# A change to a kernel

A Trainium2 kernel in raw Bass. Each change is traced through the code before it is run; then its result is given, and at the end why.

## The inputs

From the reference program:

~~~python
D_MODEL = 1024
BATCH = 1
SEQ = 512
DEPTH = 1
DEC_BATCH = 8
DEC_SEQ = 1
PAST_LEN = 2048
PAGE_SIZE = 128
MLA_HEADS = 16
Q_LORA = 384
KV_LORA = 256
NOPE_DIM = 64
ROPE_DIM = 32
V_DIM = 64
ROPE_THETA = 10000.0
Q_BLOCK = 128
SM_SCALE = 1.0 / math.sqrt(NOPE_DIM + ROPE_DIM)
SSM_EXPAND = 2
D_INNER = SSM_EXPAND * D_MODEL
SSM_HEAD_DIM = 64
SSM_HEADS = D_INNER // SSM_HEAD_DIM
SSM_GROUPS = 8
HEADS_PER_GROUP = SSM_HEADS // SSM_GROUPS
D_STATE = 128
CONV_W = 4
CONV_DIM = D_INNER + 2 * SSM_GROUPS * D_STATE
SSD_CHUNK = 128
D_FF = 4 * D_MODEL
EPS = 1e-6
IN_SPLITS = (Q_LORA, KV_LORA, ROPE_DIM, D_INNER, CONV_DIM, SSM_HEADS, D_MODEL, D_MODEL)
D_IN_PROJ = sum(IN_SPLITS)
kernel_name = "hybrid_mla_ssd_gated_decode_step"
~~~

The reference program's inputs, by name, type and shape:

~~~text
x_prompt: float32 [1, 512, 1024]
x_sample: float32 [8, 1, 1024]
cache_kv_latent: float32 [1, 160, 128, 256]
cache_k_rope: float32 [1, 160, 128, 32]
state_ssm: float32 [1, 8, 32, 64, 128]
state_conv: float32 [1, 8, 3, 4096]
page_table: int32 [8, 16]
w_in: float32 [1, 1024, 8896]
g_pre_mix: float32 [1, 1024]
g_q: float32 [1, 384]
w_uq: float32 [1, 384, 16, 96]
g_kv: float32 [1, 256]
w_uk: float32 [1, 256, 16, 64]
w_uv: float32 [1, 256, 16, 64]
w_conv: float32 [1, 4, 4096]
b_conv: float32 [1, 4096]
dt_bias: float32 [1, 32]
a_log: float32 [1, 32]
d_skip: float32 [1, 32]
g_ssm: float32 [1, 2048]
w_br_attn: float32 [1, 1024, 1024]
w_br_ssm: float32 [1, 2048, 1024]
w_out: float32 [1, 1024, 1024]
g_post_mix: float32 [1, 1024]
g_pre_mlp: float32 [1, 1024]
w_up: float32 [1, 1024, 4096]
w_down: float32 [1, 4096, 1024]
g_post_mlp: float32 [1, 1024]
~~~

## The kernel

This version passes the check below. Parts that the changes do not touch are left out, as marked.

~~~python
import numpy as np
import concourse.bass as bass
from concourse import mybir
from contextlib import ExitStack
F32 = mybir.dt.float32
F32R = mybir.dt.float32r
I32 = mybir.dt.int32
ALU = mybir.AluOpType
ACT = mybir.ActivationFunctionType
AX = mybir.AxisListType
P = 128
D_MODEL, SEQ, NB = 1024, 512, 8
T = SEQ + NB
HALF = T // 2
PAST, PAGE = 2048, 128
HEADS, Q_LORA, KV_LORA, NOPE, ROPE, V_DIM = 16, 384, 256, 64, 32, 64
# ... lines 17 to 21 left out
SM_SCALE = 1.0 / float(np.sqrt(NOPE + ROPE))
NEG = -1e30
CHUNK = 128
NCH = SEQ // CHUNK
KT = D_MODEL // P
TOKT = 65
N_PHYS = 160
PAGES = PAST // PAGE
RAWW = 3 + SEQ + 4 * NB
# ... lines 31 to 33 left out
HEAD_LIN = ["uq0", "uq1", "uk", "uv", "ql", "bB"]
TAIL_LIN = ["bc"] + [f"s{m}" for m in range(8)]
FIRST_LIN = IN_LIN
STEADY_LIN = HEAD_LIN + ["x0", "sA0", "x1", "bC", "sA1", "b", "sA2", "c", "sA3", "z0", "z1"] + TAIL_LIN
LAST_LIN = HEAD_LIN + ["sA0", "bC", "sA1", "sA2", "sA3"] + TAIL_LIN
FIRST_CH = IN_LIN
STEADY_CH = ["UQ", "UKV"] + IN_LIN + ["SA", "SB"]
# ... lines 41 to 47 stand in the diff
LIN_E = LIN_OV + 1
LIN_F = LIN_E + KT
LIN_N = LIN_F + KT
LIN_G = LIN_N + 2
LIN_H = LIN_G + 8 * 12
CH_C = len(PRE_CH)
CH_D = CH_C + len(FIRST_CH) + 7 * len(STEADY_CH) + len(LAST_CH)
CH_OV = CH_D + 2 * NB
# ... lines 56 to 63 left out
        self.index, self.slot, self.turn = index, slot, turn
    def next(self):
        return Place(self.index + 1, 1 - self.slot, self.turn + self.slot)
def fixed(n):
    return Place(n, n % 2, n // 2)
def looped(base, per, i, k):
    return Place(i * per + (base + k), (base + k) % 2, i * (per // 2) + (base + k) // 2)
# ... lines 71 to 81 left out
class Chain:
    def __init__(self, eng, sem):
        self.eng, self.sem, self.base, self.local, self.i, self.per = eng, sem, 0, 0, 0, 0
    def link(self, ins):
        self.local += 1
        ins.then_inc(self.sem, 1)
        self.eng.wait_ge(self.sem, self.i * self.per + (self.base + self.local))
    def enter(self, i, per):
        self.base += self.local
        self.local, self.i, self.per = 0, i, per
    def leave(self, trips):
        assert self.local == self.per, f"links per iteration: {self.local}, stated {self.per}"
        self.base += trips * self.per
        self.local, self.i, self.per = 0, 0, 0
SMALL = {}
ARENA = 16708
SEMAPHORES = """w_loaded0 w_loaded1 w_split w_used w_hi_done dve_chain act_chain lin_done lin_free
    x_in0 x_in1 x_in2 x_in3 consts_in ones_set pe_gate sp_gate act_gate exp_alog sq_x stat_done rstd_diag norm_val norm_hi act_ready
    dt_raw kpe_ready lat_sq sp_ln cs_ready rows_tr rows_ready kv_val kv_out kpe_out arena_free
    hist_in conv_out raw_act conv_acc conv_tanh xc_ready qbd_hi_s q_ready k_act v_act
# ... lines 102 to 109 stand in the diff
    for name, n in (("gpre", 8), ("gq", 3), ("gkv", 2), ("gssm", 16), ("gpost", 8), ("gpremlp", 8),
                    ("gpostmlp", 8), ("dskip", 16), ("dtbias", 1), ("alog", 1), ("conv", 8 * 4 * 5)):
        SMALL[name] = (at, n)
        at += n
    return at
N_SMALL = _lay_small()
def build_layer(nc, d, o):
    ctx = ExitStack()
    with ctx:
        def sb(name, shape, dt=F32):
            return ctx.enter_context(nc.sbuf_tensor(name, shape, dt))
        def sem(name):
            return ctx.enter_context(nc.semaphore(name))
        w_stage = sb("w_stage", [P, 2, 1024])
        w_hi = sb("w_hi", [P, 2, 1024], F32R)
        w_lo = sb("w_lo", [P, 2, 1024], F32R)
# ... lines 126 to 136 left out
        ident = sb("ident", [P, P])
# ... lines 138 to 140 left out
        ones = sb("ones", [P, P])
        rows = sb("rows", [P, 2, NCH, SSM_HEADS])
        cs3 = sb("cs3", [SSM_HEADS, SEQ + 16])
        csm = sb("csm", [SSM_HEADS, HPG, CHUNK])
        sdm = sb("sdm", [SSM_HEADS, HPG, 16])
        sdec = sb("sdec", [P, 2, 16])
        dtx = sb("dtx", [P, 2, NB])
        ysum = sb("ysum", [P, NB])
        qlat = sb("qlat", [P, 2, NB, HEADS])
# ... lines 150 to 157 stand in the diff
        diag_flat = sb("diag", [P, T])
        diag = diag_flat[:, :].rearrange("p (c t) -> p c t", c=8)
# ... lines 160 to 167 stand in the diff
        def part(n, pat=None, **kw):
            v = arena[:, at[0]:at[0] + n]
            at[0] += n
            assert at[0] <= ARENA, at[0]
            return v.rearrange(pat, **kw) if pat else v
        x_sb = part(KT * T, "p (k t) -> p k t", k=KT)
        sq = part(KT * T, "p (k t) -> p k t", k=KT)
        lat = part(5 * T, "p (k t) -> p k t", k=5)
        dtw = part(5 * T, "p (k t) -> p k t", k=5)
        at[0] = 0
        raw = part(4 * RAWW, "p (k t) -> p k t", k=4)
        Kt = part(2 * T, "p (h t) -> p h t", h=2)
        xc = part(4 * CONVW, "p (k t) -> p k t", k=4)
# ... lines 181 to 190 left out
        rtmp = arena[:, at[0]:at[0] + T]
        Mt = part(512, "p (h l) -> p h l", h=HPG)
        Cx = part(512, "p (h l) -> p h l", h=HPG)
        xdt = part(256)
        xdte = part(256)
        Brow = part(128)
        V = part(512, "p (c v) -> p c v", c=NCH)
        Pq = part(1024, "p (u s) -> p u s", u=2)
        PT = part(512)
        sS = part(2048, "p (t b n) -> p t b n", t=2, b=NB)
        Qt = part(2 * T, "p (h t) -> p h t", h=2)
        at[0] = 0
        kT0 = part(PAGES * 256, "p (j c) -> p j c", j=PAGES)
# ... lines 204 to 214 stand in the diff
        mix = part(KT * T, "p (k t) -> p k t", k=KT)
        sq2 = part(KT * T, "p (k t) -> p k t", k=KT)
        relu = part(2 * T + 68)[:, 68:].rearrange("p (k t) -> p k t", k=2)
        sqsum = part(T, "p (k t) -> p k t", k=1)
        lin = ctx.enter_context(nc.psum_tensor("lin", [P, 2, 2, 512], F32))
        Pb = ctx.enter_context(nc.psum_tensor("Pb", [P, 4, 512], F32))
        def small_of(name, k=0):
            a, _ = SMALL[name]
            return small[:, bass.ds(k + a, 1)] if not isinstance(k, int) else small[:, a + k:a + k + 1]
        def lin_cols(pl, lo=0, hi=P):
            return lin[lo:hi, pl.slot, :, 0:HALF]
# ... lines 226 to 234 left out
        def repeat(ap2, n):
            p_, a_ = ap2.shape
            return ap2.rearrange("p (o a) -> p o a", o=1).to_broadcast([p_, n, a_])
        S = {n: sem(n) for n in SEMAPHORES}
        block = ctx.enter_context(nc.Block())
        @block.sync
        def _(sp):
# ... lines 242 to 245 left out
            def next_chunk(n, slot):
                sp.wait_ge(S["w_split"], n - 1)
# ... lines 248 to 262 left out
            def load_keys(b, odd, latents=range(PAGES), ropes=range(PAGES)):
                lo = 64 + 32 * odd
                for j in sorted(set(latents) | set(ropes)):
                    page = sp.value_load(pages[0:1, bass.ds(b * PAGES + j, 1)], min_val=0, max_val=N_PHYS - 1)
                    if j in latents:
                        sp.dma_start((kT0, kT1)[odd][:, j, :],
                                     d["cache"][bass.ds(page, 1), :, 0:256].rearrange("a p c -> p (a c)")
                                     ).then_inc(S[f"pg_k{odd}"], 16)
                    if j in ropes:
                        sp.dma_start(ropek[lo:lo + 32, j, :],
                                     d["rope"][bass.ds(page, 1), :, :].rearrange("a p c -> p (a c)")
                                     ).then_inc(S[f"pg_k{odd}"], 16)
# ... lines 275 to 286 left out
            sp.wait_ge(S["oa_ready"], KT)
# ... lines 288 to 290 left out
            for i in range(1, NB // 2):
                for odd in range(2):
                    sp.wait_ge(S["sc_done"], i * 2 + (odd - 1))
                    sp.sem_inc(S["sp_gate"], 1)
# ... lines 295 to 298 left out
            sp.wait_ge(S["lin_free"], LIN_OV)
# ... lines 300 to 307 left out
        def _(pool):
            def split(first, last):
                for i in range(0, (last - first) // 2):
                    for j in range(2):
                        slot = (first + j) % 2
                        pool.wait_ge(S["w_hi_done"], i * 2 + (first + j + 1))
                        pool.tensor_tensor(w_lo[:, slot, :], w_stage[:, slot, :], w_hi[:, slot, :].bitcast(F32),
                                           ALU.subtract).then_inc(S["w_split"], 1)
            split(0, CH_G)
            pool.wait_ge(S["n_stat"], 1)
            for k in range(KT):
# ... lines 319 to 321 left out
                else:
                    pool.wait_ge(S["x2_sum"], k)
                    pool.tensor_tensor(sqsum[:, 0, :], sqsum[:, 0, :], sq2[:, k, :], ALU.add).then_inc(S["x2_sum"], 1)
            split(CH_G, N_CHUNKS)
        @block.tensor
        def _(pe):
            def free_slot(pl):
                if not isinstance(pl.index, int) or pl.index >= 2:
                    pe.wait_ge(S["lin_free"], pl.index - 1)
# ... lines 331 to 355 stand in the diff
            def mid_rhs(a, n):
                return [(mid_hi[:, k, :], mid_lo[:, k, :]) for k in range(a, a + n)]
            def statistics(out, src, n):
                for c in range(8):
                    for k in range(n):
                        mm = pe.matmul(out[:, c:c + 1], src[:, k, TOKT * c:TOKT * (c + 1)], ones[:, 0:1],
                                       start=(k == 0), stop=(k == n - 1))
                return mm
            def broadcast_stat(pl):
                free_slot(pl)
                for hf in range(2):
                    mm = pe.matmul(lin[:, pl.slot, hf, 0:HALF], ones[0:TOKT, :], diag[0:TOKT, 4 * hf:4 * hf + 4, :],
                                   start=True, stop=True)
                mm.then_inc(S["lin_done"], 1)
            K8 = [k * P for k in range(KT)]
# ... lines 371 to 373 left out
            statistics(Pb[0:TOKT, 2, 0:8], sq, 2).then_inc(S["stat_done"], 1)
# ... lines 375 to 381 left out
            for c in range(NCH):
                tr = pe.transpose(Pb[:, 3, 128 + 32 * c:160 + 32 * c], dtw[0:32, 0, CHUNK * c:CHUNK * (c + 1)],
                                  ident[0:32, 0:32])
            tr.then_inc(S["rows_tr"], 1)
            pe.wait_ge(S["lat_sq"], 3)
            statistics(Pb[0:TOKT, 2, 8:16], sq[:, 0:3, :], 3).then_inc(S["stat_done"], 1)
            pe.wait_ge(S["lat_sq"], 5)
            statistics(Pb[0:TOKT, 0, 0:8], sq[:, 3:5, :], 2).then_inc(S["stat_done"], 1)
# ... lines 390 to 393 left out
            def group(i):
# ... lines 395 to 412 left out
                def transposes(u):
                    q, pb = u % 4, u % 2
                    pe.wait_ge(S["prob_ready"], g * 8 + (u + 1))
                    for j in range(q + 1):
                        tr = pe.transpose(Pb[:, 2, j * P:(j + 1) * P], Pq[:, pb, j * P:(j + 1) * P], ident[:, :])
                    tr.then_inc(S["pt_done"], 1)
                def values(u):
                    h, q, pb = u // 4, u % 4, u % 2
                    pe.wait_ge(S["pt_ready"], g * 8 + (u + 1))
                    for j in range(q + 1):
                        mm = pe.matmul(Pb[64 * h:64 * h + 64, pb, 0:P], V[:, j, 64 * h:64 * h + 64],
                                       PT[:, j * P:(j + 1) * P], start=(j == 0), stop=(j == q))
                    mm.then_inc(S["pv_done"], 1)
# ... lines 426 to 447 left out
                for h in range(2):
                    linear(c_lin(i, f"uq{h}"), c_chunk(i, "UQ"), [k * 256 + h * P for k in range(3)], mid_rhs(0, 3),
                           opens=(h == 0))
                ch = c_chunk(i, "UKV")
# ... lines 452 to 454 left out
                for c in range(NCH):
                    for k in range(2):
# ... lines 457 to 460 left out
                        for n, (x, w) in enumerate(((a, wh), (a, wl), (b, wh))):
                            mm = pe.matmul(lin[:, pl.slot, 0, c * P:(c + 1) * P], x, w,
                                           start=(k == 0 and n == 0), stop=(k == 1 and n == 2))
                mm.then_inc(S["lin_done"], 1)
                pl = c_lin(i, "ql")
                free_slot(pl)
                pe.wait_ge(S["lin_free"], c_lin(i, "uq1").index + 1)
                for k in range(2):
                    out = lin[:, pl.slot, 0, 16 * k:16 * k + 16]
                    for n, (w, r) in enumerate(((w_hi, qbd_hi), (w_hi, qbd_lo), (w_lo, qbd_hi))):
                        mm = pe.matmul(out, w[:, ch.slot, 256 + k * P:384 + k * P], r[:, :],
                                       start=(n == 0), stop=(n == 2))
                mm.then_inc(S["lin_done"], 1)
# ... lines 474 to 477 left out
                def on_all(name, k):
                    pl = c_lin(i, name)
                    free_slot(pl)
                    for b in range(NB):
                        mm = pe.matmul(lin[:, pl.slot, b // 4, (b % 4) * P:(b % 4 + 1) * P],
                                       xc[:, k, SAMP0 + 4 * b:SAMP0 + 4 * b + 1].to_broadcast([P, P]), ident[:, :],
                                       start=True, stop=True)
                    mm.then_inc(S["lin_done"], 1)
                on_all("bB", 2)
                pe.wait_ge(S["q_ready"], g * 2 + 2)
                pe.wait_ge(S["lin_free"], c_lin(i, "uv").index + 1)
# ... lines 489 to 511 left out
                statistics(Pb[0:TOKT, 2, 0:8], sqg, 2).then_inc(S["g_stat"], 1)
                pe.wait_ge(S["g_diag"], g + 1)
                broadcast_stat(c_lin(i, "bc"))
                for m in range(8):
                    linear(c_lin(i, f"s{m}"), c_chunk(i, "SA" if m < 4 else "SB"),
                           [(m % 4) * P, 512 + (m % 4) * P], mid_rhs(5, 2), opens=(m % 4 == 0),
                           rhs_ready=(S["g_ready"], g * 2) if m == 0 else None)
            group(0)
            for i in range(1, GROUPS):
# ... lines 521 to 578 stand in the diff
            for pr in range(8):
                ch = fixed(CH_OV + pr // 4)
                if pr % 4 == 0:
                    pe.wait_ge(S["w_split"], ch.index + 1)
                for k in range(2):
                    off = (pr % 4) * 256 + k * P
                    view = [x[:, k * P:(k + 1) * P].rearrange("p (b h) -> p b h", b=NB)[:, :, 2 * pr:2 * pr + 2]
                            for x in (olat_hi, olat_lo)]
                    for n, (w, r) in enumerate(((w_hi, view[0]), (w_hi, view[1]), (w_lo, view[0]))):
                        mm = pe.matmul(lin[:, pl.slot, 0, 16 * pr:16 * pr + 16], w[:, ch.slot, off:off + P], r,
                                       start=(k == 0 and n == 0), stop=(k == 1 and n == 2))
                        if pr % 4 == 0 and k == 0 and n == 0:
                            open_chunk(ch, mm)
            mm.then_inc(S["lin_done"], 1)
            pe.wait_ge(S["oa_ready"], KT)
            pe.wait_ge(S["ov_ready"], 2)
# ... lines 595 to 597 left out
            pe.wait_ge(S["mg_ready"], KT)
# ... lines 599 to 602 left out
            statistics(Pb[0:TOKT, 0, 0:8], sqsum, 1).then_inc(S["n_stat"], 1)
# ... lines 604 to 606 left out
            statistics(Pb[0:TOKT, 0, 8:16], sqsum, 1).then_inc(S["n_stat"], 1)
# ... lines 608 to 628 left out
            statistics(Pb[0:TOKT, 0, 0:8], sqsum, 1).then_inc(S["n_stat"], 1)
# ... lines 630 to 632 left out
        def _(act):
            chain = Chain(act, S["act_chain"])
            def done(pl):
                act.wait_ge(S["lin_done"], pl.index + 1)
            def round_chunk(ch):
                act.wait_ge(S[f"w_loaded{ch.slot}"], ch.turn * 16 + 16)
                if not (isinstance(ch.index, int) and ch.index < 2):
                    act.wait_ge(S["w_used"], ch.index - 1)
                act.activation(w_hi[:, ch.slot, :], w_stage[:, ch.slot, :], ACT.Copy).then_inc(S["w_hi_done"], 1)
# ... lines 642 to 646 left out
            act.activation(ahead[:, :], small_of("alog")[0:32, :], ACT.Exp).then_inc(S["exp_alog"], 1)
            round_chunk(fixed(0))
            for k in range(KT):
                act.wait_ge(S["norm_val"], k + 1)
                act.activation(act_hi[:, k, :], sq[:, k, :], ACT.Copy).then_inc(S["norm_hi"], 1)
            round_chunk(fixed(1))
            done(fixed(1))
            act.activation(cols(dtw[0:32, 0, :]), lin_cols(fixed(1), 0, 32), ACT.Identity,
                           bias=small_of("dtbias")[0:32, :]).then_inc(S["dt_raw"], 1)
# ... lines 656 to 674 left out
            def group(i):
# ... lines 676 to 733 left out
                def exponent(u):
                    q, pb = u % 4, u % 2
                    act.wait_ge(S["max_bias"], g * 8 + (u + 1))
                    act.activation(Pq[:, pb, 0:(q + 1) * P], Pb[:, pb, 0:(q + 1) * P], ACT.Exp,
                                   bias=sm[:, 2 + pb:3 + pb], scale=SM_SCALE, accum_out=sm[:, 4 + pb:5 + pb]
# ... lines 739 to 758 left out
                def weights_out(u):
                    q = u % 4
                    act.wait_ge(S["pt_done"], g * 8 + (u + 1))
                    act.activation(PT[:, 0:(q + 1) * P], Pb[:, 2, 0:(q + 1) * P], ACT.Copy).then_inc(S["pt_ready"], 1)
                def output_out(u):
                    h, q, pb = u // 4, u % 4, u % 2
                    act.wait_ge(S["pv_done"], g * 8 + (u + 1))
                    act.activation(at_g(o_attn[64 * h:64 * h + 64], g)[:, q * P:(q + 1) * P],
                                   Pb[64 * h:64 * h + 64, pb, 0:P], ACT.Copy).then_inc(S["o_ready"], 1)
                for c in range(NCH):
# ... lines 769 to 773 left out
                    act.activation(Brow[:, :], lin[:, pl.slot, 1, 256:384], ACT.Copy).then_inc(S["a_row"], 1)
# ... lines 775 to 778 left out
                    act.activation(seg[:, :, :], seg[:, :, :], ACT.Exp).then_inc(S["a_exp"], 1)
# ... lines 780 to 807 left out
                for t in range(2):
                    act.wait_ge(S["g_val"], g * 2 + (t + 1))
                    act.activation(mid_hi[:, 5 + t, :], yT[:, t, :], ACT.Copy).then_inc(S["g_hi"], 1)
# ... lines 811 to 820 left out
            def load_rows(b, first, last):
                for j in range(first, last):
                    page = act.value_load(pages[0:1, bass.ds(b * PAGES + j, 1)], min_val=0, max_val=N_PHYS - 1)
                    act.dma_start(kr[:, j, :], d["cache"][bass.ds(page, 1), :, 256:512].rearrange("a p c -> p (a c)")
                                  ).then_inc(S["pg_r"], 16)
            for k in range(KT):
                act.wait_ge(S["lin_done"], LIN_D)
                act.activation(mid_hi[:, k, 0:SEQ], o_attn[:, k, :], ACT.Copy).then_inc(S["oa_hi"], 1)
            act.wait_ge(S["groups_over"], 3)
            for n in ("st_out0", "st_out1", "state_out", "conv_out"):
                act.wait_ge(S[n], 16 * GROUPS)
            act.wait_ge(S["kpe_out"], 16)
            for j in range(PAGES // 2):
# ... lines 834 to 866 stand in the diff
            round_chunk(fixed(CH_E))
            done(fixed(LIN_OV))
            for h in range(2):
                src = lin[64 * h:64 * h + 64, LIN_OV % 2, 0, 0:128].rearrange("p (k b h) -> p k b h", k=8, h=2)
                act.activation(mid_hi[64 * h:64 * h + 64, :, SEQ:T], src[:, :, :, h], ACT.Copy).then_inc(S["ov_hi"], 1)
            for i in range(0, KT // 2):
                for j in range(2):
                    round_chunk(looped(CH_E, 2, i, j + 1))
                    act.wait_ge(S["mg_val"], i * 2 + (j + 1))
                    act.activation(at_g(act_hi, i * 2 + j), etmp[:, j, :], ACT.Copy).then_inc(S["mg_hi"], 1)
            for i in range(0, KT // 2):
                for j in range(2):
                    pl = looped(LIN_F, 2, i, j)
# ... lines 880 to 885 left out
            for k in range(KT):
                act.wait_ge(S["h_val"], k + 1)
                act.activation(act_hi[:, k, :], mix[:, k, :], ACT.Copy).then_inc(S["h_hi"], 1)
            def up(lin_at, ch_at, blk_slot):
                for j in range(4):
# ... lines 891 to 894 left out
                    act.wait_ge(S["lin_free"], pl.index + 1)
# ... lines 896 to 909 left out
            for k in range(KT):
                if k % 2 == 0 and k < 6:
                    round_chunk(fixed(ca + 9 + k // 2))
                act.wait_ge(S["lin_free"], LIN_H - KT + k + 1)
                act.activation(sq2[:, k, :], acc[:, k, :], ACT.Square).then_inc(S["acc_sq"], 1)
        @block.vector
        def _(dve):
            chain = Chain(dve, S["dve_chain"])
            link = chain.link
            def done(pl):
                dve.wait_ge(S["lin_done"], pl.index + 1)
# ... lines 921 to 931 left out
            def normed(n, src, gain, pl, val, hi_of, lo_of, s_val, s_hi, s_ready, base):
                done(pl)
                def low(k):
                    dve.wait_ge(s_hi, base + k + 1)
                    dve.tensor_tensor(lo_of(k), val(k), hi_of(k).bitcast(F32), ALU.subtract).then_inc(s_ready, 1)
                for k in range(n):
                    dve.scalar_tensor_tensor(cols(val(k)), cols(src(k)), gain(k), lin_cols(pl), ALU.mult, ALU.mult
                                             ).then_inc(s_val, 1)
                    if k:
                        low(k - 1)
                low(n - 1)
                dve.nop().then_inc(S["lin_free"], 1)
# ... lines 944 to 949 stand in the diff
                a, n = SMALL[name]
                link(dve.tensor_scalar(small[:, a:a + n], small[:, a:a + n], 0.5, None, ALU.mult))
            dve.wait_ge(S["exp_alog"], 1)
            link(dve.tensor_scalar(ahead[:, :], ahead[:, :], -1.0, None, ALU.mult))
            for k in range(1, 4):
                dve.wait_ge(S["sq_x"], k + 1)
                add = dve.tensor_tensor(sq[:, 0:2, :], sq[:, 0:2, :], sq[:, 2 * k:2 * k + 2, :], ALU.add)
                if k < 3:
                    link(add)
            add.then_inc(S["x_sum"], 1)
            dve.wait_ge(S["stat_done"], 1)
            inverse_rms(Pb[0:TOKT, 2, 0:8], 1.0 / D_MODEL, S["rstd_diag"])
# ... lines 962 to 964 left out
            def softplus():
# ... lines 966 to 978 left out
                for c in range(NCH):
                    last = dve.tensor_tensor_scan(cs3[:, CHUNK * c:CHUNK * (c + 1)], m_[:, 0:CHUNK],
                                                  u_[:, CHUNK * c:CHUNK * (c + 1)], 0.0, ALU.mult, ALU.add)
                last.then_inc(S["cs_ready"], 1)
# ... lines 983 to 988 left out
            dve.tensor_copy(kpe_s[64:96, :], Kt[64:96, 0, SEQ:T]).then_inc(S["lin_free"], 1)
            for k in range(5):
                done(fixed(2 + k))
                dve.wait_ge(S["lat_sq"], k + 1)
                dve.tensor_copy(cols(lat[:, k, :]), lin_cols(fixed(2 + k))).then_inc(S["lin_free"], 1)
# ... lines 994 to 1013 left out
            def group(i):
# ... lines 1015 to 1017 left out
                def raw_samples(k):
                    if has_in:
# ... lines 1020 to 1024 left out
                        dve.tensor_copy(raw[:, k, SAMP0 + 3:RAWW:4], lin[:, pl.slot, 1, HALF - NB:HALF]
                                        ).then_inc(S["lin_free"], 1)
# ... lines 1027 to 1139 left out
                dve.tensor_copy(cols(Kt[0:64, 1, :]), lin_cols(pl, 64, 128)).then_inc(S["lin_free"], 1)
# ... lines 1141 to 1164 left out
                for t in range(2):
                    link(dve.tensor_tensor(sT[:, :, :], bB, spread(dtx[:, t, :], STATE), ALU.mult))
                    dve.tensor_tensor(sS[:, t], sS[:, t], sT[:, :, :], ALU.add).then_inc(S["st_new"], 1)
                    dve.wait_ge(S["st_new"], g * 2 + (t + 1))
                dve.nop().then_inc(S["lin_free"], 1)
                raw_samples(0)
                row_max(0)
                def sample_y(t):
# ... lines 1173 to 1178 left out
                    if t == 1:
                        dve.nop().then_inc(S["lin_free"], 1)
# ... lines 1181 to 1218 left out
                dve.nop().then_inc(S["lin_free"], 1)
# ... lines 1220 to 1223 left out
                for m in range(8):
                    pl = c_lin(i, f"s{m}")
                    done(pl)
                    dve.tensor_tensor(cols(acc[:, m, :]), cols(acc[:, m, :]), lin_cols(pl), ALU.add
                                      ).then_inc(S["lin_free"], 1)
# ... lines 1229 to 1234 left out
            group(0)
            for i in range(1, GROUPS):
                group(i)
            group(GROUPS)
            dve.drain().then_inc(S["groups_over"], 1)
            for k in range(KT):
                dve.wait_ge(S["oa_hi"], k + 1)
# ... lines 1242 to 1302 stand in the diff
            for h in range(2):
                dve.wait_ge(S["ov_hi"], h + 1)
                src = lin[64 * h:64 * h + 64, LIN_OV % 2, 0, 0:128].rearrange("p (k b h) -> p k b h", k=8, h=2)
                dve.tensor_tensor(mid_lo[64 * h:64 * h + 64, :, SEQ:T], src[:, :, :, h],
                                  mid_hi[64 * h:64 * h + 64, :, SEQ:T].bitcast(F32), ALU.subtract
                                  ).then_inc(S["ov_ready"], 1)
            dve.wait_ge(S["ov_ready"], 2)
            dve.nop().then_inc(S["lin_free"], 1)
            for i in range(0, KT // 2):
                for j in range(2):
                    pl = looped(LIN_E, 2, i, j)
                    m = i * 2 + j
                    done(pl)
                    dve.scalar_tensor_tensor(cols(etmp[:, j, :]), cols(at_g(sga, m)), 1.0, lin_cols(pl),
                                             ALU.add, ALU.mult).then_inc(S["lin_free"], 1)
                    dve.wait_ge(S["lin_free"], pl.index + 1)
                    dve.tensor_tensor(etmp[:, j, :], etmp[:, j, :], at_g(acc, m), ALU.add).then_inc(S["mg_val"], 1)
                    dve.wait_ge(S["mg_hi"], i * 2 + (j + 1))
                    dve.tensor_tensor(at_g(act_lo, m), etmp[:, j, :], at_g(act_hi, m).bitcast(F32), ALU.subtract
                                      ).then_inc(S["mg_ready"], 1)
            dve.memset(acc[:, :, :], 0.0)
            link(dve.memset(sqsum[:, 0, :], 0.0))
            for i in range(0, KT // 2):
                for j in range(2):
                    pl = looped(LIN_F, 2, i, j)
                    dve.wait_ge(S["mix_sq"], i * 2 + (j + 1))
                    dve.tensor_copy(cols(at_g(mix, i * 2 + j)), lin_cols(pl)).then_inc(S["lin_free"], 1)
# ... lines 1330 to 1337 left out
            for k in range(KT):
                link(dve.scalar_tensor_tensor(cols(mix[:, k, :]), cols(mix[:, k, :]), small_of("gpost", k),
                                              lin_cols(pl), ALU.mult, ALU.mult))
                dve.tensor_tensor(x2[:, k, :], x2[:, k, :], mix[:, k, :], ALU.add).then_inc(S["x2_val"], 1)
            dve.nop().then_inc(S["lin_free"], 1)
# ... lines 1343 to 1346 left out
            def up(lin_at, blk_slot, blk):
                for j in range(4):
                    pl = lin_at(j)
                    dve.wait_ge(S["relu_a"], blk * 4 + (j + 1))
                    dve.tensor_tensor(cols(relu[:, j % 2, :]), lin_cols(pl), cols(relu[:, j % 2, :]), ALU.mult
                                      ).then_inc(S["lin_free"], 1)
# ... lines 1353 to 1364 left out
            def down(lin_at, last=False):
                for m in range(8):
                    pl = lin_at(m)
                    done(pl)
                    dve.tensor_tensor(cols(acc[:, m, :]), cols(acc[:, m, :]), lin_cols(pl), ALU.add
                                      ).then_inc(S["lin_free"], 1)
# ... lines 1371 to 1397 left out
def weight_stream(w_in, w_uq, w_uk, w_uv, w_br_attn, w_br_ssm, w_out, w_up, w_down):
# ... lines 1399 to 1402 left out
    def put(*parts):
        at = 0
# ... lines 1405 to 1464 left out
def lay_out(x):
# ... lines 1466 to 1470 left out
    ch = {"x0": 0, "x1": P}
# ... lines 1472 to 1479 left out
    for name, (at, n) in SMALL.items():
# ... lines 1481 to 1484 left out
    at, n = SMALL["conv"]
# ... lines 1486 to 1536 left out
~~~

## The check

Each version is built for the chip and then run in the instruction-level simulator with its race detector on. The run must end, and the outputs must be finite and agree with the reference within bounds. A version can fail by a data race, a semaphore race, a deadlock, NaN or inf, wrong values, a read of memory that it has not written, or a refusal by the build. The simulator fills memory that was never written with NaN and refuses most reads of bytes that still belong to an earlier tile.

## Change 1, to the kernel above

~~~diff
--- before.py
+++ after.py
@@ -41,7 +41,7 @@
 LAST_CH = ["UQ", "UKV", "SA", "SB"]
 PRE_LIN = ["bcx", "misc", "q0", "q1", "q2", "kv0", "kv1", "bcq", "bckv"]
 PRE_CH = ["misc", "q0", "q1", "q2", "kv0", "kv1"]
-ROW_LIN = ["SN", "ga", "PT", "gb", "OL", "OT"]
+ROW_LIN = ["SN", "ga", "gb"]
 LIN_C = len(PRE_LIN)
 LIN_D = LIN_C + len(FIRST_LIN) + 7 * len(STEADY_LIN) + len(LAST_LIN)
 LIN_OV = LIN_D + NB * len(ROW_LIN)
@@ -102,8 +102,8 @@
     sdm_ready sdec_mm st_in0 st_in1 st_new st_out0 st_out1 scores max_bias exp_done prob_ready
     pt_done pt_ready pv_done o_ready csm_ready a_row a_seg a_exp b_ready y_done state_ready state_out
     yg_ready sqg_ready g_stat g_diag g_val g_hi g_ready z_tanh groups_over
-    oa_hi oa_ready pg_k0 pg_k1 pg_r qb_ready sc_done s_bias s_exp  pn_ready ga_tanh gb_tanh
-    olat_hi_s olat_ready ov_hi ov_ready mg_val mg_hi mg_ready
+    oa_hi oa_ready pg_k0 pg_k1 pg_r qb_ready sc_done s_bias s_exp  ga_tanh gb_tanh
+    bias_row top_row m_row m_col s_own s_mix p_tr p_row o_lat o_row o_sum o_done olat_hi_s olat_ready ov_hi ov_ready mg_val mg_hi mg_ready
     x_sum mix_sum x2_sum acc_sum mix_sq x_again n_stat n_diag x2_val x2_sq h_val h_hi h_ready relu_a f_hi f_ready acc_sq y_val y_out""".split()
 def _lay_small():
     at = 0
@@ -150,8 +150,8 @@
         qpe_s = sb("qpe_s", [P, NB, HEADS])
         kpe_s = sb("kpe_s", [P, NB])
         ckv_s = sb("ckv_s", [P, 2, NB])
-        qlb = sb("qlb", [P, 2, HEADS])
-        qpb = sb("qpb", [P, HEADS])
+        qlb = sb("qlb", [P, 2, 32])
+        qpb = sb("qpb", [P, 32])
         olat = sb("olat", [P, 2, NB, HEADS])
         pages = sb("pages", [1, NB * PAGES], I32)
         st = sb("st", [P, 3, 8])
@@ -160,8 +160,6 @@
         snb = sb("snb", [P, 3])
         sm = sb("sm", [P, 8])
         sms = sb("sms", [P, 8])
-        pnd = sb("pnd", [16, 16])
-        pnb = sb("pnb", [P, 16])
         ahead = sb("ahead", [SSM_HEADS, 1])
         arena = sb("arena", [P, ARENA])
         at = [0]
@@ -204,11 +202,18 @@
         kT1 = o_attn[:, :, :].rearrange("p k t -> p (k t)").rearrange("p (j c) -> p j c", j=PAGES)
         kr = part(PAGES * 256, "p (j c) -> p j c", j=PAGES)
         ropek = part(PAGES * PAGE, "p (j t) -> p j t", j=PAGES)
-        Pexp = part(PAST + 4)
-        PTs = part(256, "p (j h) -> p j h", j=PAGES)
+        Pexp = part(PAST // 4)
+        PTs = part(512, "p (i c) -> p i c", i=4)
+        ol_sb = part(256)
+        own_head = part(HEADS)
+        mix_w = part(HEADS)
+        sum_w = part(HEADS)
+        rl = part(HEADS)
+        pnb = part(HEADS)
+        srow = part(256)
+        at[0] = ARENA - KT * T
         sga = part(KT * T, "p (k t) -> p k t", k=KT)
         tg = diag_flat
-        ol_sb = diag_flat[0:16, 0:256]
         at[0] = 0
         x2 = part(KT * T, "p (k t) -> p k t", k=KT)
         etmp = arena[:, at[0]:at[0] + 2 * T].rearrange("p (k t) -> p k t", k=2)
@@ -331,25 +336,34 @@
             def open_chunk(ch, first_matmul):
                 if not isinstance(ch.index, int) or ch.index >= 1:
                     first_matmul.then_inc(S["w_used"], 1)
-            def linear(pl, ch, offs, rhs, opens=True, between=None, rhs_ready=None):
+            def linear(pl, ch, offs, rhs, opens=True, between=None, rhs_ready=None, at_turn=None):
                 if opens:
-                    pe.wait_ge(S["w_split"], ch.index + 1)
+                    pe.wait_ge(S["w_hi_done"], ch.index + 1)
                 free_slot(pl)
                 n = len(offs)
-                first = True
-                for k, (off, (rh, rl)) in enumerate(zip(offs, rhs)):
-                    if between and k == 3 * n // 4:
-                        between()
-                    if rhs_ready:
-                        pe.wait_ge(rhs_ready[0], rhs_ready[1] + (k + 1))
-                    for w, r, p in ((w_hi, rh, 0), (w_hi, rl, 1), (w_lo, rh, 2)):
+                def passes(k, of):
+                    off, (rh, rl) = offs[k], rhs[k]
+                    for w, r, p in of:
+                        r = (rh, rl)[r]
                         for hf in range(2):
                             mm = pe.matmul(lin[:, pl.slot, hf, 0:HALF], w[:, ch.slot, off:off + P],
                                            r[:, hf * HALF:(hf + 1) * HALF],
                                            start=(k == 0 and p == 0), stop=(k == n - 1 and p == 2))
-                            if first and opens:
+                            if opens and k == 0 and p == 0 and hf == 0:
                                 open_chunk(ch, mm)
-                            first = False
+                    return mm
+                for k in range(n):
+                    if at_turn and k in at_turn:
+                        at_turn[k]()
+                    if rhs_ready:
+                        pe.wait_ge(rhs_ready[0], rhs_ready[1] + (k + 1))
+                    passes(k, ((w_hi, 0, 0), (w_hi, 1, 1)))
+                if opens:
+                    pe.wait_ge(S["w_split"], ch.index + 1)
+                if between:
+                    between()
+                for k in range(n):
+                    mm = passes(k, ((w_lo, 0, 2),))
                 mm.then_inc(S["lin_done"], 1)
             def act_rhs(n=KT):
                 return [(act_hi[:, k, :], act_lo[:, k, :]) for k in range(n)]
@@ -521,58 +535,70 @@
                 group(i)
             group(GROUPS)
             pe.drain().then_inc(S["groups_over"], 1)
-            per = len(ROW_LIN)
-            def row(i, odd):
-                b = i * 2 + odd
+            def row_lin(b, name):
+                return fixed(LIN_D + b * len(ROW_LIN) + ROW_LIN.index(name))
+            def row_scores(b):
+                odd, bank = b % 2, b % 2
                 lo = 64 + 32 * odd
-                def pl_of(name):
-                    return looped(LIN_D, 2 * per, i, odd * per + ROW_LIN.index(name))
                 pe.wait_ge(S["qb_ready"], b + 1)
-                pl = pl_of("SN")
+                pl = row_lin(b, "SN")
                 free_slot(pl)
                 for k in range(2):
-                    pe.matmul(lin[0:16, pl.slot, 0, 0:1], qlb[:, k, :], snb[:, k:k + 1], start=(k == 0), stop=False)
-                pe.matmul(lin[0:16, pl.slot, 0, 0:1], qpb[lo:lo + 32, :], snb[lo:lo + 32, 2:3], start=False, stop=True
+                    pe.matmul(lin[0:1, pl.slot, 0, 0:32], snb[:, k:k + 1], qlb[:, k, :], start=(k == 0), stop=False)
+                pe.matmul(lin[0:1, pl.slot, 0, 0:32], snb[lo:lo + 32, 2:3], qpb[lo:lo + 32, :], start=False, stop=True
                           ).then_inc(S["lin_done"], 1)
-                pe.wait_ge(S[f"pg_k{odd}"], i * (32 * PAGES) + 32 * PAGES)
+                pe.wait_ge(S[f"pg_k{odd}"], (b // 2 + 1) * (32 * PAGES))
+                if b >= 2:
+                    pe.wait_ge(S["s_exp"], b - 1)
+                for k in range(2):
+                    for n in range(4):
+                        pe.matmul(Pb[32 * n:32 * n + 32, bank, :], qlb[:, k, :],
+                                  (kT0, kT1)[odd][:, 4 * n:4 * n + 4, k * P:(k + 1) * P], start=(k == 0), stop=False)
                 for n in range(4):
-                    for k in range(2):
-                        pe.matmul(Pb[0:16, n, :], qlb[:, k, :], (kT0, kT1)[odd][:, 4 * n:4 * n + 4, k * P:(k + 1) * P],
-                                  start=(k == 0), stop=False)
-                    mm = pe.matmul(Pb[0:16, n, :], qpb[lo:lo + 32, :], ropek[lo:lo + 32, 4 * n:4 * n + 4, :],
-                                   start=False, stop=True)
+                    mm = pe.matmul(Pb[32 * n:32 * n + 32, bank, :], qpb[lo:lo + 32, :],
+                                   ropek[lo:lo + 32, 4 * n:4 * n + 4, :], start=False, stop=True)
                 mm.then_inc(S["sc_done"], 1)
-                linear(pl_of("ga"), looped(CH_D, 4, i, 2 * odd), K8, act_rhs())
-                pl = pl_of("PT")
-                free_slot(pl)
+            def row_tops(b):
+                pe.wait_ge(S["s_bias"], b + 1)
+                pe.matmul(lin[0:1, row_lin(b, "SN").slot, 1, 0:P], sms[:, 0:1], ident[:, :], start=True, stop=True
+                          ).then_inc(S["top_row"], 1)
+            def row_spread(b):
+                pe.wait_ge(S["m_row"], b + 1)
+                pe.matmul(lin[:, row_lin(b, "SN").slot, 1, P:P + 1], srow[0:1, 0:P], ones[0:1, 0:1], start=True, stop=True
+                          ).then_inc(S["m_col"], 1)
                 pe.wait_ge(S["s_exp"], b + 1)
-                pe.sem_inc(S["pe_gate"], 1)
-                for j in range(PAGES):
-                    tr = pe.transpose(lin[:, pl.slot, 0, 16 * j:16 * j + 16], Pexp[0:16, j * P:(j + 1) * P],
-                                      ident[0:16, 0:16])
-                tr.then_inc(S["lin_done"], 1)
-                linear(pl_of("gb"), looped(CH_D, 4, i, 2 * odd + 1), K8, act_rhs())
-                pl = pl_of("OL")
-                free_slot(pl)
-                pe.wait_ge(S["lin_free"], pl_of("PT").index + 1)
-                pe.wait_ge(S["pg_r"], b * (16 * PAGES) + 16 * PAGES)
-                for j in range(PAGES):
-                    mm = pe.matmul(lin[0:16, pl.slot, 0, 0:256], PTs[:, j, :], kr[:, j, :],
-                                   start=(j == 0), stop=(j == PAGES - 1))
-                mm.then_inc(S["lin_done"], 1)
-                pl = pl_of("OT")
-                free_slot(pl)
-                pe.wait_ge(S["pn_ready"], b + 1)
-                pe.matmul(lin[:, pl.slot, 1, 0:16], ones[0:16, :], pnd[:, :], start=True, stop=True)
-                pe.wait_ge(S["lin_free"], pl_of("OL").index + 1)
-                pe.sem_inc(S["pe_gate"], 1)
+                for i in range(4):
+                    tr = pe.transpose(Pb[:, 2, i * P:(i + 1) * P], Pexp[:, i * P:(i + 1) * P], ident[:, :])
+                tr.then_inc(S["p_tr"], 1)
+            def row_values(b):
+                pe.wait_ge(S["p_row"], b + 1)
+                pe.wait_ge(S["pg_r"], (b + 1) * (16 * PAGES))
+                if b:
+                    pe.wait_ge(S["o_done"], b)
+                for i in range(4):
+                    for n in range(4):
+                        mm = pe.matmul(Pb[32 * n:32 * n + 32, 3, 0:256], PTs[:, i, 32 * n:32 * n + 32],
+                                       kr[:, 4 * n + i, :], start=(i == 0), stop=(i == 3))
+                mm.then_inc(S["o_lat"], 1)
+            def row_merge(b):
+                pe.wait_ge(S["lin_free"], row_lin(b, "SN").index + 1)
+                pe.wait_ge(S["s_own"], b + 1)
+                pe.matmul(Pb[:, 3, 288:304], ones[:, :], sum_w, start=True, stop=False)
+                pe.matmul(Pb[:, 3, 288:304], ones[0:1, :], srow[0:1, 192:208], start=False, stop=True)
+                pe.matmul(Pb[:, 3, 304:320], ones[0:1, :], srow[0:1, 192:208], start=True, stop=True)
+                pe.wait_ge(S["o_row"], b + 1)
                 for k in range(2):
-                    tr = pe.transpose(lin[:, pl.slot, 0, 16 * k:16 * k + 16], ol_sb[:, k * P:(k + 1) * P],
-                                      ident[0:16, 0:16])
-                tr.then_inc(S["lin_done"], 1)
-            for i in range(0, NB // 2):
-                for odd in range(2):
-                    row(i, odd)
+                    mm = pe.matmul(Pb[:, 3, 256 + 16 * k:272 + 16 * k], ol_sb[:, k * P:(k + 1) * P], mix_w,
+                                   start=True, stop=True)
+                mm.then_inc(S["o_sum"], 1)
+            for b in range(NB):
+                row_scores(b)
+                if b:
+                    row_merge(b - 1)
+                linear(row_lin(b, "ga"), fixed(CH_D + 2 * b), K8, act_rhs(),
+                       at_turn={3: lambda: row_tops(b), 7: lambda: row_spread(b)})
+                linear(row_lin(b, "gb"), fixed(CH_D + 2 * b + 1), K8, act_rhs(), between=lambda: row_values(b))
+            row_merge(NB - 1)
             pl = fixed(LIN_OV)
             free_slot(pl)
             pe.wait_ge(S["olat_ready"], 1)
@@ -834,33 +860,36 @@
                 page = act.value_load(pages[0:1, j:j + 1], min_val=0, max_val=N_PHYS - 1)
                 act.dma_start(ropek[64:96, j, :], d["rope"][bass.ds(page, 1), :, :].rearrange("a p c -> p (a c)")
                               ).then_inc(S["pg_k0"], 16)
-            load_rows(0, 0, 12)
-            round_chunk(fixed(CH_D + 1))
-            per = len(ROW_LIN)
+            load_rows(0, 0, PAGES)
             def row(b, last):
                 def pl_of(name):
-                    return looped(LIN_D, per, b, ROW_LIN.index(name))
+                    return fixed(LIN_D + b * len(ROW_LIN) + ROW_LIN.index(name))
                 act.wait_ge(S["s_bias"], b + 1)
-                act.activation(Pexp[0:16, 0:PAST], Pb[0:16, :, :].rearrange("p a b -> p (a b)"), ACT.Exp,
-                               bias=sms[0:16, 2:3], scale=SM_SCALE, accum_out=sms[0:16, 3:4])
-                act.activation(Pexp[0:16, PAST:PAST + 1], Pexp[0:16, PAST:PAST + 1], ACT.Exp,
-                               bias=sms[0:16, 2:3], scale=SM_SCALE).then_inc(S["s_exp"], 1)
+                act.activation(Pexp[:, :], Pb[:, b % 2, :], ACT.Exp, bias=sms[:, 1:2], scale=SM_SCALE,
+                               accum_out=sms[:, 3:4]).then_inc(S["s_exp"], 1)
+                round_chunk(fixed(CH_D + 2 * b + 1))
+                act.wait_ge(S["m_col"], b + 1)
+                act.activation(sms[:, 4:5], lin[:, pl_of("SN").slot, 1, P:P + 1], ACT.Exp, bias=sms[:, 2:3],
+                               scale=-SM_SCALE).then_inc(S["s_mix"], 1)
+                act.wait_ge(S["bias_row"], b + 1)
+                act.activation(srow[0:1, 192:224], srow[0:1, 160:192], ACT.Exp, scale=SM_SCALE).then_inc(S["s_own"], 1)
+                act.wait_ge(S["p_tr"], b + 1)
+                act.activation(PTs[:, :, :], Pb[:, 2, :].rearrange("p (i c) -> p i c", i=4), ACT.Copy
+                               ).then_inc(S["p_row"], 1)
                 done(pl_of("ga"))
                 act.activation(cols(at_g(sga, b)), lin_cols(pl_of("ga")), ACT.Tanh, scale=0.5
                                ).then_inc(S["ga_tanh"], 1)
-                load_rows(b, 12, PAGES)
+                round_chunk(fixed(CH_D + 2 * b + 2))
+                if not last:
+                    act.wait_ge(S["o_lat"], b + 1)
+                    act.sem_inc(S["act_gate"], 1)
+                    load_rows(b + 1, 0, PAGES)
                 done(pl_of("gb"))
                 act.activation(cols(tg[:, :]), lin_cols(pl_of("gb")), ACT.Tanh, scale=0.5).then_inc(S["gb_tanh"], 1)
-                round_chunk(looped(CH_D, 2, b, 2))
-                if not last:
-                    act.wait_ge(S["lin_done"], pl_of("OL").index + 1)
-                    act.sem_inc(S["act_gate"], 1)
-                    load_rows(b + 1, 0, 12)
-                    round_chunk(looped(CH_D, 2, b, 3))
             for b in range(0, NB - 1):
                 row(b, False)
             row(NB - 1, True)
-            act.wait_ge(S["lin_free"], LIN_OV)
+            act.wait_ge(S["o_done"], NB)
             act.activation(olat_hi[:, :], olat[:, :, :, :].rearrange("p k b h -> p (k b h)"), ACT.Copy
                            ).then_inc(S["olat_hi_s"], 1)
             round_chunk(fixed(CH_OV + 1))
@@ -944,6 +973,8 @@
             dve.memset(ones[:, :], 1.0).then_inc(S["ones_set"], 1)
             dve.memset(qbd_hi[:, :].bitcast(F32), 0.0)
             dve.memset(qbd_lo[:, :].bitcast(F32), 0.0)
+            dve.memset(qlb[:, :, :], 0.0)
+            dve.memset(qpb[:, :], 0.0)
             dve.memset(acc[:, :, :], 0.0)
             dve.wait_ge(S["consts_in"], 16 * 6)
             for name in ("conv", "gssm", "gpost"):
@@ -1242,61 +1273,59 @@
                 dve.tensor_tensor(mid_lo[:, k, 0:SEQ], o_attn[:, k, :], mid_hi[:, k, 0:SEQ].bitcast(F32), ALU.subtract
                                   ).then_inc(S["oa_ready"], 1)
             dve.wait_ge(S["groups_over"], 3)
-            per = len(ROW_LIN)
-            def queries(i, odd):
-                lo = 64 + 32 * odd
-                one = bass.ds(i * 2 + odd, 1)
-                dve.tensor_copy(qlb[:, :, :], qlat[:, :, one, :].rearrange("p k o h -> p k (o h)"))
-                dve.tensor_copy(qpb[lo:lo + 32, :], qpe_s[64:96, one, :].rearrange("p o h -> p (o h)"))
-                dve.tensor_copy(snb[:, 0:2], ckv_s[:, :, one].rearrange("p k o -> p (k o)"))
-                dve.tensor_copy(snb[lo:lo + 32, 2:3], kpe_s[64:96, one]).then_inc(S["qb_ready"], 1)
-            def row(i, odd, last=False):
-                b = i * 2 + odd
-                one = bass.ds(b, 1)
+            def queries(b):
+                lo = 64 + 32 * (b % 2)
+                dve.tensor_copy(qlb[:, :, 0:HEADS], qlat[:, :, b, :])
+                dve.tensor_copy(qpb[lo:lo + 32, 0:HEADS], qpe_s[64:96, b, :])
+                dve.tensor_copy(snb[:, 0:2], ckv_s[:, :, b])
+                dve.tensor_copy(snb[lo:lo + 32, 2:3], kpe_s[64:96, b:b + 1]).then_inc(S["qb_ready"], 1)
+            def row_out(b):
+                dve.wait_ge(S["o_sum"], b + 1)
+                link(dve.reciprocal(rl, Pb[:, 3, 288:304]))
+                link(dve.tensor_tensor(pnb, Pb[:, 3, 304:320], rl, ALU.mult))
+                for k in range(2):
+                    link(dve.tensor_tensor(olat[:, k, b, :], Pb[:, 3, 256 + 16 * k:272 + 16 * k], rl, ALU.mult))
+                    ol = dve.scalar_tensor_tensor(olat[:, k, b, :], pnb, ckv_s[:, k, b:b + 1], olat[:, k, b, :],
+                                                  ALU.mult, ALU.add)
+                ol.then_inc(S["o_done"], 1)
+            def row(b):
                 def pl_of(name):
-                    return looped(LIN_D, 2 * per, i, odd * per + ROW_LIN.index(name))
+                    return fixed(LIN_D + b * len(ROW_LIN) + ROW_LIN.index(name))
                 dve.wait_ge(S["sc_done"], b + 1)
-                link(dve.reduce_max(sms[0:16, 0:1], Pb[0:16, :, :].rearrange("p a b -> p (a b)"), AX.X))
-                pl = pl_of("SN")
-                done(pl)
-                link(dve.tensor_tensor(sms[0:16, 1:2], lin[0:16, pl.slot, 0, 0:1], sms[0:16, 0:1], ALU.max))
-                dve.tensor_copy(Pexp[0:16, PAST:PAST + 1], lin[0:16, pl.slot, 0, 0:1]).then_inc(S["lin_free"], 1)
-                dve.tensor_scalar(sms[0:16, 2:3], sms[0:16, 1:2], -SM_SCALE, None, ALU.mult).then_inc(S["s_bias"], 1)
-                dve.wait_ge(S["s_exp"], b + 1)
-                link(dve.tensor_tensor(sms[0:16, 4:5], sms[0:16, 3:4], Pexp[0:16, PAST:PAST + 1], ALU.add))
-                link(dve.reciprocal(sms[0:16, 5:6], sms[0:16, 4:5]))
-                dve.tensor_scalar(pnd[:, :], ident[0:16, 0:16], Pexp[0:16, PAST:PAST + 1], sms[0:16, 5:6],
-                                  ALU.mult, ALU.mult).then_inc(S["pn_ready"], 1)
+                link(dve.reduce_max(sms[:, 0:1], Pb[:, b % 2, :], AX.X))
+                dve.tensor_scalar(sms[:, 2:3], sms[:, 0:1], SM_SCALE, None, ALU.mult)
+                dve.tensor_scalar(sms[:, 1:2], sms[:, 0:1], -SM_SCALE, None, ALU.mult).then_inc(S["s_bias"], 1)
+                if b < NB - 1:
+                    queries(b + 1)
+                if b:
+                    row_out(b - 1)
+                slot = pl_of("SN").slot
+                dve.wait_ge(S["top_row"], b + 1)
+                link(dve.reduce_max(srow[0:1, 128:160], lin[0:1, slot, 1, 0:P].rearrange("p (n h) -> p h n", n=4), AX.X))
+                dve.tensor_tensor(srow[0:1, 0:P].rearrange("p (n h) -> p n h", n=4),
+                                  repeat(lin[0:1, slot, 0, 0:32], 4), repeat(srow[0:1, 128:160], 4), ALU.max
+                                  ).then_inc(S["m_row"], 1)
+                dve.wait_ge(S["m_row"], b + 1)
+                dve.tensor_tensor(srow[0:1, 160:192], lin[0:1, slot, 0, 0:32], srow[0:1, 0:32], ALU.subtract
+                                  ).then_inc(S["bias_row"], 1)
+                dve.wait_ge(S["s_mix"], b + 1)
+                dve.tensor_scalar(mix_w, own_head, sms[:, 4:5], None, ALU.mult)
+                dve.tensor_scalar(sum_w, own_head, sms[:, 4:5], sms[:, 3:4], ALU.mult, ALU.mult
+                                  ).then_inc(S["lin_free"], 1)
+                dve.wait_ge(S["lin_free"], pl_of("SN").index + 1)
                 dve.wait_ge(S["ga_tanh"], b + 1)
                 dve.nop().then_inc(S["lin_free"], 1)
-                if not last:
-                    queries(i + odd, 1 - odd)
-                pl = pl_of("PT")
-                done(pl)
-                dve.tensor_copy(PTs[:, :, :], lin[:, pl.slot, 0, 0:256].rearrange("p (j h) -> p j h", j=PAGES)
-                                ).then_inc(S["lin_free"], 1)
+                dve.wait_ge(S["o_lat"], b + 1)
+                dve.tensor_copy(ol_sb, Pb[:, 3, 0:256]).then_inc(S["o_row"], 1)
                 dve.wait_ge(S["gb_tanh"], b + 1)
                 dve.scalar_tensor_tensor(at_g(acc, b), tg[:, :], 1.0, at_g(acc, b), ALU.add, ALU.mult
                                          ).then_inc(S["lin_free"], 1)
-                pl = pl_of("OL")
-                done(pl)
-                dve.wait_ge(S["lin_free"], pl_of("gb").index + 1)
-                dve.tensor_scalar(ol_sb, lin[0:16, pl.slot, 0, 0:256], sms[0:16, 5:6], None, ALU.mult
-                                  ).then_inc(S["lin_free"], 1)
-                pl = pl_of("OT")
-                done(pl)
-                link(dve.tensor_copy(pnb[:, :], lin[:, pl.slot, 1, 0:16]))
-                for k in range(2):
-                    ol = dve.scalar_tensor_tensor(olat[:, k, one, :].rearrange("p o h -> p (o h)"), pnb[:, :],
-                                                  ckv_s[:, k, one], lin[:, pl.slot, 0, 16 * k:16 * k + 16],
-                                                  ALU.mult, ALU.add)
-                ol.then_inc(S["lin_free"], 1)
-            queries(0, 0)
-            for i in range(0, NB // 2 - 1):
-                for odd in range(2):
-                    row(i, odd)
-            row(NB // 2 - 1, 0)
-            row(NB // 2 - 1, 1, last=True)
+            for n in range(4):
+                link(dve.tensor_copy(own_head[32 * n:32 * n + 32, :], ident[32 * n:32 * n + 32, 32 * n:32 * n + HEADS]))
+            queries(0)
+            for b in range(NB):
+                row(b)
+            row_out(NB - 1)
             dve.wait_ge(S["olat_hi_s"], 1)
             dve.tensor_tensor(olat_lo[:, :], olat[:, :, :, :].rearrange("p k b h -> p (k b h)"),
                               olat_hi[:, :].bitcast(F32), ALU.subtract).then_inc(S["olat_ready"], 1)
~~~

### Trace

1. Hunks in order.
- `ROW_LIN` shrinks to SN, ga, gb, so `LIN_OV = LIN_D + 24`.
- Semaphores: `pn_ready` goes; `bias_row` to `o_done` come in.
- `qlb` and `qpb` widen to 32 columns; `pnd` and the `pnb` tensor go.
- Arena: `Pexp` 512, `PTs` 512, `ol_sb` 256, five tiles of 16, `srow` 256; `sga` is pinned at `ARENA - KT*T`.
- `linear`: opens on `w_hi_done`, runs all hi passes, waits `w_split`, calls `between`, runs the lo passes; adds `at_turn`.
- PE rows: scores in `Pb` bank `b % 2`, four quadrants; tops and spread in the SN slot, bank 1; transposes in bank 2; values and merge in bank 3.
- ACT rows: new exps, `PTs` copy, moved `round_chunk` and `load_rows`.
- DVE: memsets of `qlb`, `qpb`; `own_head`; new `row` and `row_out`.

2. Space. `kT0` 4096 + `kr` 4096 + `ropek` 2048 = 10240. `Pexp` ends at 10752, `PTs` 11264, `ol_sb` 11520, the five small tiles 11600, `srow` 11856. `sga` starts at 16708 − 4160 = 12548, the same as the old 10240 + 2052 + 256. Nothing overlaps. `own_head` is written after `dve.wait_ge(S["groups_over"], 3)`; the middle of the group layout under it is left out.

3. `lin` slots, with L = `LIN_D`. Row b has SN = L+3b, ga = L+3b+1, gb = L+3b+2. DVE gives three `lin_free` per row: on `sum_w`, on the nop after `ga_tanh`, on the `acc` update. gb shares SN's slot and waits `lin_free >= L+3b+1`, the `sum_w` increment. That follows `s_mix`, so ACT's read of `lin[:, slot, 1, P:P+1]` is over. Totals after row 7: L+24 = `LIN_OV`.

4. Chunks. Row b rounds `CH_D+2b+1` and `CH_D+2b+2`; row 7 ends on `CH_D+16 = CH_OV`, then `CH_OV+1` follows. The rounding of `CH_D` itself is in lines left out. `round_chunk(CH_D+2b+1)` waits `w_used >= CH_D+2b`, given by ga(b)'s first matmul, which needs nothing from ACT's row b. Does the reordered `linear` read `w_lo` early? The lo passes stand behind `pe.wait_ge(S["w_split"], ch.index + 1)`; calls with `opens=False` come after an opener that waited. `start` is on k=0, p=0 for each `hf` bank, and the inserted matmuls write other banks. Other callers of `between` are left out.

5. Cycle check, row 1. PE `row_scores(1)` needs `qb_ready 2`, issued in DVE `row(0)`. `row_merge(0)` needs `s_own 1` and `o_row 1`, both from row 0. DVE `row(1)` gives `s_bias 2`, then `row_out(0)` needs `o_sum 1` from that merge. `row_tops(1)` gives `top_row`, DVE gives `m_row`, `row_spread` gives `m_col`, ACT gives `s_mix`. `row_values(1)` needs `p_row 2`, `o_done 1` and `pg_r 512`; ACT issued those 16 loads after `o_lat 1`. Every wait has an earlier producer.

6. Banks 0, 1, 2 of `Pb`. The four score groups sit in different quadrants of one bank; the Trainium skill, PSUM — Partial Sum Buffer, states that such groups are independent. DVE's `reduce_max` precedes `s_bias`, ACT's exp follows it. Reuse at b ≥ 2 waits `s_exp >= b-1`, the exp of row b−2. Bank 2 of row b+1 is written after `row_values(b)` waited `p_row b+1`. In the SN slot, DVE's read of bank 1 precedes `m_row`, which gates the spread matmul; its later read is of bank 0 while ACT reads bank 1.

7. Small SBUF tiles. `sms[:, 0:1]` is rewritten in row b+1, after DVE waited `top_row b+1`. `sms[:, 3:4]` is rewritten after `s_bias b+2`, behind `dve.wait_ge(S["lin_free"], SN.index + 1)`. `mix_w`, `sum_w`, `ol_sb` and `srow[160:192]` are rewritten after `row_out(b)` waited `o_sum b+1`. `srow[192:224]` waits `bias_row`, which follows the same point. Columns 16:32 of `qlb` and `qpb` hold the memset zeros, so padded heads score 0 and stay finite. Each new DVE instruction has at most one PSUM tensor input.

8. Arithmetic. Quadrant n, column block i is page 4n+i, and `row_values` reads `kr[:, 4*n + i, :]`. The weight is exp(scale·(max_n − M)) from `bias=sms[:, 2:3]`, `scale=-SM_SCALE`. The sum adds the own-token term from `srow[192:208]`. The indices agree.

9. Bank 3, values against `row_out`. `row_values(b)` writes columns 0:256 after `pe.wait_ge(S["o_done"], b)`, so DVE's reads of 256:320 for row b−1 are finished. That line closes it.

10. Bank 3, merge against the `ol_sb` copy. DVE runs `dve.wait_ge(S["o_lat"], b + 1)` and then `dve.tensor_copy(ol_sb, Pb[:, 3, 0:256]).then_inc(S["o_row"], 1)`, on all 128 partitions. `row_merge(b)` issues three matmuls into `Pb[:, 3, 288:304]` and `Pb[:, 3, 304:320]` and only afterwards reaches `pe.wait_ge(S["o_row"], b + 1)`. Does any earlier PE wait order those three behind the copy? For b = 0, PE's waits between `o_lat 1` and them are:
- `qb_ready 2`: from `queries(1)`, early in DVE `row(0)`, before the copy.
- `lin_free >= L+2` in `free_slot(SN(1))`: the nop after `ga_tanh`, issued one step before the copy. The increment after the copy is L+3, which PE first waits for in ga(1), after the merge.
- `pg_k1 >= 512`: key DMAs, whose printed gate is `oa_ready`.
- `lin_free >= L+1` and `s_own 1`: both earlier than the copy.
None follows the copy. A middle row adds `s_exp >= b`, an exp that precedes `o_lat b+1`. For b = 7 the merge follows gb(7) directly, with only `lin_free >= L+22` and `s_own 8`. The columns are disjoint, but the Trainium skill, PSUM — Partial Sum Buffer, states that a TensorE write and a VectorE read on one bank × quadrant collide even at different addresses, and that the guard must be by bank. The old `OT` block kept `OL` in a separate slot with its own `lin_free` wait; that wait went with it. The pair is unordered in all eight rows.

11. Tail. `act.wait_ge(S["o_done"], NB)` covers the `olat` writes of `row_out(7)`. What SP does after `lin_free >= LIN_OV` is left out.

12. Weighing. Counts, chunks and indices agree, and no cycle appears. The one fault on the printed lines is step 10: three merge matmuls into bank 3 with no semaphore ordering them against DVE's read of that bank, first at `row_merge(0)`. The missing order holds on every schedule, although the lo passes and scores usually let the copy finish first, so a check that went by actual overlap alone could miss it. The forecast is a PSUM bank conflict reported as a data race.

Verdict before the run: it fails with a data race (chance of passing: 27 in 100).

### Result

The version failed with a data race.

~~~text
PsumBankConflict: PSUM bank conflict (core 0): PE WRITE(Pb) and the earlier DVE READ(Pb) both use PSUM bank 7, partitions 0-31, and nothing orders them: the earlier instruction is DVE instruction #1399 and engine PE is only synchronized with DVE instructions through #1398.
Prior Instruction I-21620 : DVE TensorCopy wait:S[o_lat]>=1 out=[dt.float32@arena_set+11264:[[16708, 128], [1, 256]]] in=[dt.float32@Pb_set+1536:[[2048, 128], [1, 256]]]  update:S[o_row]++1
Current Instruction I-9380 :  PE Matmult wait:S[s_own]>=1 out=[dt.float32@Pb_set+1824:[[2048, 128], [1, 16]]] in=[dt.float32@arena_set+11552:[[16708, 128], [1, 16]], dt.float32@ones_set:[[128, 128], [1, 128]]] start_tensor_calc=True stop_tensor_calc=False tile_size=(128, 128) tile_position=(0, 0) 
~~~

## Trying a fix

Step 10 found this fault. DVE #1399 is its `ol_sb` copy, updating `o_row`; PE's write at `Pb` column 1824 is bank 3's column 288, the first `sum_w` matmul, behind only `s_own`. The existing `o_row` wait must precede all the merge matmuls; no other printed place shows the slip.

~~~diff
--- before.py
+++ after.py
@@ -584,8 +584,8 @@
                 pe.wait_ge(S["lin_free"], row_lin(b, "SN").index + 1)
                 pe.wait_ge(S["s_own"], b + 1)
+                pe.wait_ge(S["o_row"], b + 1)
                 pe.matmul(Pb[:, 3, 288:304], ones[:, :], sum_w, start=True, stop=False)
                 pe.matmul(Pb[:, 3, 288:304], ones[0:1, :], srow[0:1, 192:208], start=False, stop=True)
                 pe.matmul(Pb[:, 3, 304:320], ones[0:1, :], srow[0:1, 192:208], start=True, stop=True)
-                pe.wait_ge(S["o_row"], b + 1)
                 for k in range(2):
                     mm = pe.matmul(Pb[:, 3, 256 + 16 * k:272 + 16 * k], ol_sb[:, k * P:(k + 1) * P], mix_w,
~~~

Every bank 3 write of `row_merge(b)` now follows the copy that reads the bank. The moved wait cannot close a cycle: the copy needs `o_lat` and `ga_tanh` of the same row, both fed by earlier PE work, and no instruction between the two positions feeds it. No count or space total changes. The remaining risk is a second fault in later rows or in left-out lines, hidden because the run stopped in row 0. Chance of passing: 77 in 100.

The patched version passed the check.

The run confirms that the moved wait cures the fault, and the check finds no second one behind it; the patched version was not run on a chip. "behind only `s_own`" is false: `pe.wait_ge(S["lin_free"], row_lin(b, "SN").index + 1)` also stands before that matmul, though it too precedes the copy.

## Why change 1 failed

The deciding rule is in the Trainium skill, PSUM — Partial Sum Buffer: two engines on one bank × quadrant must be ordered by a semaphore, even at disjoint columns. Before the change, `OL` and `OT` lay in different `lin` slots, so the matmul issued ahead of the `lin_free` wait for `OL` wrote another bank than the one DVE read.

On a chip an overlap would raise `PSUM_COLLISION` and could give `ol_sb` wrong data; whether the timing overlaps there is not run.

The trace in hindsight. Step 10 decided it: it listed PE's waits before `row_merge(0)` and named the pair that the message reports. The result settles the doubt in step 12: the report rests on missing order ("nothing orders them"), not on an observed overlap. Steps 2, 4, 5 and 11 rested partly on left-out lines (group layout, rounding of `CH_D`, key loads, SP tail); the patched version passes the simulator with them unchanged. The trace named no second fault, and the passing run shows none.

To carry over. When a change packs several results into disjoint columns of one PSUM bank, check that the first matmul that follows another engine's read or write of that bank × quadrant stands behind a wait on that access, and not only the matmul that consumes the copied data.
